# Rework of the kernel's tail: the last MLP-down tile, the final RMS norm, the residual and the output stores

A Trainium2 kernel in Tile, reviewed for correctness before it was run.

## The reference

~~~python
import jax, jax.numpy as jnp
from jax import lax
import numpy as np
D_MODEL = 2048
BATCH = 1
SEQ = 256
DEPTH = 1
DEC_BATCH = 8
DEC_SEQ = 1
PAST_LEN = 2048
PAGE_SIZE = 128
N_BRANCH = 3
BRANCH_WIDTH = D_MODEL // 2
SGU_GROUPS = 8
SGU_CHUNK = 128
SGU_GROUP_WIDTH = BRANCH_WIDTH // SGU_GROUPS
HG_HEADS = 8
HG_DK = BRANCH_WIDTH // HG_HEADS
HG_DV = BRANCH_WIDTH // HG_HEADS
GLA_HEADS = 4
GLA_DK_TOTAL = BRANCH_WIDTH // 2
GLA_DK = GLA_DK_TOTAL // GLA_HEADS
GLA_DV = BRANCH_WIDTH // GLA_HEADS
GLA_RANK = 16
GLA_TAU = 16.0
D_FF = 4 * D_MODEL
REC_CHUNK = 64
EPS = 1e-6
IN_SPLITS = (2 * BRANCH_WIDTH, BRANCH_WIDTH, BRANCH_WIDTH, BRANCH_WIDTH, BRANCH_WIDTH, GLA_DK_TOTAL, GLA_DK_TOTAL, BRANCH_WIDTH, BRANCH_WIDTH, GLA_RANK, N_BRANCH * D_MODEL)
IN_WIDTH = sum(IN_SPLITS)
kernel_name = 'hybrid_sgu_hgrn2_gla_decoder_step'
def rmsnorm(x, g):
    xf = x.astype(jnp.float32)
    y = xf * lax.rsqrt(jnp.mean(xf * xf, axis=-1, keepdims=True) + EPS)
    return (y * g.astype(jnp.float32)).astype(x.dtype)
def layernorm(x, g, b):
    xf = x.astype(jnp.float32)
    mu = jnp.mean(xf, axis=-1, keepdims=True)
    xc = xf - mu
    y = xc * lax.rsqrt(jnp.mean(xc * xc, axis=-1, keepdims=True) + EPS)
    return (y * g.astype(jnp.float32) + b.astype(jnp.float32)).astype(x.dtype)
def head_rmsnorm(o, g):
    y = o * lax.rsqrt(jnp.mean(o * o, axis=-1, keepdims=True) + EPS)
    return y * g.astype(jnp.float32)
def gated_linear_recurrence(q, k, v, log_f, s0):
    B, T, H, _ = q.shape
    dv = v.shape[-1]
    C = min(REC_CHUNK, T)
    n = -(-T // C)
    pad = n * C - T
    def prep(a):
        a = jnp.pad(a.astype(jnp.float32), ((0, 0), (0, pad), (0, 0), (0, 0)))
        return a.reshape(B, n, C, H, a.shape[-1]).transpose(1, 0, 2, 3, 4)
    qs, ks, vs, ls = prep(q), prep(k), prep(v), prep(log_f)
    causal = jnp.tril(jnp.ones((C, C), dtype=bool))[None, :, :, None, None]
    def step(S, inp):
        qc, kc, vc, lc = inp
        b = jnp.cumsum(lc, axis=1)
        diff = b[:, :, None] - b[:, None, :]
        decay = jnp.exp(jnp.where(causal, diff, -jnp.inf))
        att = jnp.einsum('bthd,bshd,btshd->bhts', qc, kc, decay)
        o = jnp.einsum('bhts,bshv->bthv', att, vc) + jnp.einsum('bthd,bhdv->bthv', qc * jnp.exp(b), S)
        b_last = b[:, -1]
        S = jnp.exp(b_last)[..., None] * S + jnp.einsum('bshd,bshv->bhdv', kc * jnp.exp(b_last[:, None] - b), vc)
        return S, o
    S, os_ = lax.scan(step, s0.astype(jnp.float32), (qs, ks, vs, ls))
    o = os_.transpose(1, 0, 2, 3, 4).reshape(B, n * C, H, dv)[:, :T]
    return o, S
def spatial_gating(u, v, w_s, b_s):
    B, T, G, e = v.shape
    n = -(-T // SGU_CHUNK)
    pad = n * SGU_CHUNK - T
    vp = jnp.pad(v, ((0, 0), (0, pad), (0, 0), (0, 0))).reshape(B, n, SGU_CHUNK, G, e)
    mask = jnp.tril(jnp.ones((SGU_CHUNK, SGU_CHUNK), dtype=v.dtype))
    s = jnp.einsum('gnm,bcmge->bcnge', w_s * mask, vp) + b_s.T[:, :, None]
    s = s.reshape(B, n * SGU_CHUNK, G, e)[:, :T]
    return u * s
def hgrn_lower_bounds(hg_lb):
    p = jax.nn.softmax(hg_lb.astype(jnp.float32), axis=0)
    return jnp.maximum(jnp.cumsum(p, axis=0) - p[0:1], 0.0)
def trunk(x, c, s_hg, s_gla, p):
    B, T, _ = x.shape
    lb_all = hgrn_lower_bounds(p['hg_lb'])
    hg_states, gla_states, v_rows = [], [], []
    offsets = [int(o) for o in np.cumsum(IN_SPLITS)[:-1]]
    for l in range(DEPTH):
        mod = jax.nn.silu(c) @ p['w_ada'][l] + p['b_ada'][l]
        sh1, sc1, gt1, sh2, sc2, gt2 = jnp.split(mod[:, None, :], 6, axis=-1)
        h = rmsnorm(x, p['g_pre_mix'][l]) * (1.0 + sc1) + sh1
        z = h @ p['w_in'][l]
        (z_uv, hq, hf, hi, hg, gq, gk, gv, gr, glr, z_gate) = jnp.split(z, offsets, axis=-1)
        uv = jax.nn.gelu(z_uv)
        u, v = jnp.split(uv, 2, axis=-1)
        v = layernorm(v, p['sgu_ln_g'][l], p['sgu_ln_b'][l])
        v_rows.append(v)
        y_a = spatial_gating(u.reshape(B, T, SGU_GROUPS, SGU_GROUP_WIDTH), v.reshape(B, T, SGU_GROUPS, SGU_GROUP_WIDTH), p['sgu_w_s'][l], p['sgu_b_s'][l]).reshape(B, T, BRANCH_WIDTH)
        lb = lb_all[l].reshape(HG_HEADS, HG_DK)
        zf = hf.astype(jnp.float32).reshape(B, T, HG_HEADS, HG_DK)
        log_f = jnp.logaddexp(jnp.log(lb), jnp.log1p(-lb) + jax.nn.log_sigmoid(zf))
        k_hg = (1.0 - lb) * jax.nn.sigmoid(-zf)
        q_hg = jax.nn.silu(hq.astype(jnp.float32)).reshape(B, T, HG_HEADS, HG_DK)
        o_hg, S_hg = gated_linear_recurrence(q_hg, k_hg, hi.reshape(B, T, HG_HEADS, HG_DV), log_f, s_hg[l])
        y_b = (head_rmsnorm(o_hg, p['hg_norm_g'][l]).reshape(B, T, BRANCH_WIDTH) * jax.nn.silu(hg.astype(jnp.float32))).astype(x.dtype)
        log_a = jax.nn.log_sigmoid((glr @ p['gla_w_up'][l] + p['gla_b_up'][l]).astype(jnp.float32)) / GLA_TAU
        q_g = gq.reshape(B, T, GLA_HEADS, GLA_DK)
        k_g = gk.reshape(B, T, GLA_HEADS, GLA_DK).astype(jnp.float32) * (GLA_DK ** -0.5)
        o_g, S_g = gated_linear_recurrence(q_g, k_g, gv.reshape(B, T, GLA_HEADS, GLA_DV), log_a.reshape(B, T, GLA_HEADS, GLA_DK), s_gla[l])
        y_c = (head_rmsnorm(o_g, p['gla_norm_g'][l]).reshape(B, T, BRANCH_WIDTH) * jax.nn.silu(gr.astype(jnp.float32))).astype(x.dtype)
        gates = jax.nn.sigmoid(z_gate).reshape(B, T, N_BRANCH, D_MODEL)
        branches = (y_a, y_b, y_c)
        merged = gates[:, :, 0] * (branches[0] @ p['w_branch'][l, 0])
        for n_b in range(1, N_BRANCH):
            merged = merged + gates[:, :, n_b] * (branches[n_b] @ p['w_branch'][l, n_b])
        out = merged @ p['w_out'][l]
        x = x + gt1 * rmsnorm(out, p['g_post_mix'][l])
        h2 = rmsnorm(x, p['g_pre_mlp'][l]) * (1.0 + sc2) + sh2
        y2 = jnp.square(jax.nn.relu(h2 @ p['w_mlp_up'][l])) @ p['w_mlp_down'][l]
        x = x + gt2 * rmsnorm(y2, p['g_post_mlp'][l])
        hg_states.append(S_hg)
        gla_states.append(S_g)
    return x, jnp.stack(hg_states), jnp.stack(gla_states), jnp.stack(v_rows)
def setup_inputs(seed: int = 0) -> dict:
    key = jax.random.key(seed)
    ks = jax.random.split(key, 32)
    def nrm(k, shape, scale):
        return jax.random.normal(k, shape, jnp.float32) * scale
    def gain(k, shape):
        return 1.0 + 0.1 * jax.random.normal(k, shape, jnp.float32)
    return {
        'x_prompt': nrm(ks[0], (BATCH, SEQ, D_MODEL), 1.0),
        'x_sample': nrm(ks[1], (DEC_BATCH, DEC_SEQ, D_MODEL), 1.0),
        'state_hgrn': nrm(ks[2], (DEPTH, DEC_BATCH, HG_HEADS, HG_DK, HG_DV), 0.5),
        'state_gla': nrm(ks[3], (DEPTH, DEC_BATCH, GLA_HEADS, GLA_DK, GLA_DV), 0.5),
        'c_prompt': nrm(ks[4], (BATCH, D_MODEL), 1.0),
        'c_sample': nrm(ks[5], (DEC_BATCH, D_MODEL), 1.0),
        'w_ada': nrm(ks[6], (DEPTH, D_MODEL, 6 * D_MODEL), 0.5 * D_MODEL ** -0.5),
        'b_ada': nrm(ks[7], (DEPTH, 6 * D_MODEL), 0.01),
        'g_pre_mix': gain(ks[8], (DEPTH, D_MODEL)),
        'g_post_mix': gain(ks[9], (DEPTH, D_MODEL)),
        'g_pre_mlp': gain(ks[10], (DEPTH, D_MODEL)),
        'g_post_mlp': gain(ks[11], (DEPTH, D_MODEL)),
        'w_in': nrm(ks[12], (DEPTH, D_MODEL, IN_WIDTH), D_MODEL ** -0.5),
        'sgu_ln_g': gain(ks[13], (DEPTH, BRANCH_WIDTH)),
        'sgu_ln_b': nrm(ks[14], (DEPTH, BRANCH_WIDTH), 0.01),
        'sgu_w_s': nrm(ks[15], (DEPTH, SGU_GROUPS, SGU_CHUNK, SGU_CHUNK), SGU_CHUNK ** -0.5),
        'sgu_b_s': gain(ks[16], (DEPTH, SGU_GROUPS, SGU_CHUNK)),
        'hg_lb': nrm(ks[17], (DEPTH, BRANCH_WIDTH), 1.0),
        'hg_norm_g': gain(ks[18], (DEPTH, HG_DV)),
        'gla_w_up': nrm(ks[19], (DEPTH, GLA_RANK, GLA_DK_TOTAL), GLA_RANK ** -0.5),
        'gla_b_up': nrm(ks[20], (DEPTH, GLA_DK_TOTAL), 0.1),
        'gla_norm_g': gain(ks[21], (DEPTH, GLA_DV)),
        'w_branch': nrm(ks[22], (DEPTH, N_BRANCH, BRANCH_WIDTH, D_MODEL), BRANCH_WIDTH ** -0.5),
        'w_out': nrm(ks[23], (DEPTH, D_MODEL, D_MODEL), D_MODEL ** -0.5),
        'w_mlp_up': nrm(ks[24], (DEPTH, D_MODEL, D_FF), D_MODEL ** -0.5),
        'w_mlp_down': nrm(ks[25], (DEPTH, D_FF, D_MODEL), D_FF ** -0.5),
    }
def reference(x_prompt, x_sample, state_hgrn, state_gla, c_prompt, c_sample, w_ada, b_ada, g_pre_mix, g_post_mix, g_pre_mlp, g_post_mlp, w_in, sgu_ln_g, sgu_ln_b, sgu_w_s, sgu_b_s, hg_lb, hg_norm_g, gla_w_up, gla_b_up, gla_norm_g, w_branch, w_out, w_mlp_up, w_mlp_down):
    params = {
        'w_ada': w_ada, 'b_ada': b_ada,
        'g_pre_mix': g_pre_mix, 'g_post_mix': g_post_mix,
        'g_pre_mlp': g_pre_mlp, 'g_post_mlp': g_post_mlp,
        'w_in': w_in, 'sgu_ln_g': sgu_ln_g, 'sgu_ln_b': sgu_ln_b,
        'sgu_w_s': sgu_w_s, 'sgu_b_s': sgu_b_s,
        'hg_lb': hg_lb, 'hg_norm_g': hg_norm_g,
        'gla_w_up': gla_w_up, 'gla_b_up': gla_b_up, 'gla_norm_g': gla_norm_g,
        'w_branch': w_branch, 'w_out': w_out,
        'w_mlp_up': w_mlp_up, 'w_mlp_down': w_mlp_down,
    }
    zero_hg = jnp.zeros((DEPTH, BATCH, HG_HEADS, HG_DK, HG_DV), jnp.float32)
    zero_gla = jnp.zeros((DEPTH, BATCH, GLA_HEADS, GLA_DK, GLA_DV), jnp.float32)
    y_prompt, hgrn_prompt, gla_prompt, _ = trunk(x_prompt, c_prompt, zero_hg, zero_gla, params)
    y_sample, hgrn_sample, gla_sample, sgu_v_sample = trunk(x_sample, c_sample, state_hgrn, state_gla, params)
    return (y_prompt, y_sample, hgrn_prompt, gla_prompt, hgrn_sample, gla_sample, sgu_v_sample)
_drawn_inputs = setup_inputs
def setup_inputs(seed=0):
    import zlib
    import numpy as np
    out = dict(_drawn_inputs(seed))
    spreads = {}
    factors = {'sgu_ln_b': 5.788, 'sgu_b_s': 2.796, 'hg_norm_g': 3.735, 'gla_norm_g': 3.447}
    for name, (base, spread) in spreads.items():
        noise = np.random.default_rng([zlib.crc32(name.encode()), seed]).standard_normal(out[name].shape)
        drawn = base * np.exp(spread * noise) if base else spread * noise
        out[name] = __import__('jax').numpy.asarray(drawn.astype(out[name].dtype))
    for name, factor in factors.items():
        out[name] = (out[name] * factor).astype(out[name].dtype)
    return out
~~~

## The kernel before

This version passed the check below.

Parts that the change does not touch are left out, as marked.

~~~python
from contextlib import ExitStack
import concourse.bass as bass
import concourse.tile as tile
from concourse import mybir
from concourse._compat import with_exitstack
F32 = mybir.dt.float32
F32R = mybir.dt.float32r
I32 = mybir.dt.int32
AF = mybir.ActivationFunctionType
ALU = mybir.AluOpType
PSUM = bass.MemoryType.PSUM
DRAM = bass.MemoryType.DRAM
P = 128
D = 2048
KT = D // P
NP = 256
NS = 8
NT = NP + NS
NC = 1 + NS
BW = 1024
FF = 8192
EPS = 1e-6
GLA_TAU = 16.0
GLA_SCALE = 128.0 ** -0.5
LEVELS = (16, 8, 4, 2, 1)
KC = 4
CW = 256
RAW_BUFS = 4
ADA_RAW = 2
SPLIT_BUFS = 6
NBLK = 28
CHUNKS = (2, 2, 4, 4, 4)
RATES = ((1.8, 0.5), (1.6, 0.5), (1.25, 0.5), (1.0, 0.5))
ST_BUFS = 4
VB_BUFS = 2
N_PRE = 6
PRE_AT = (2, 3, 4)
ADA_BATCH = 4
ADA_LEAD = 3
PAIRED = 72
LOAD_AHEAD = 5
SPLIT_AHEAD = 2
N_BRANCH = 3
READY = object()
SLOT_WAIT = 4
HELD_OWED = 1.0
LEVELS_HELD = 3
FETCHED = 3
AGE = 2
ADA_LAND = 4
# ... lines 51 to 59 left out
):
    nc = tc.nc
    V, S, T = nc.vector, nc.scalar, nc.tensor
    cp = ctx.enter_context(tc.tile_pool(name="cp", bufs=1))
    blkp = ctx.enter_context(tc.tile_pool(name="blkp", bufs=NBLK))
    rawp = ctx.enter_context(tc.tile_pool(name="rawp", bufs=RAW_BUFS))
    splp = ctx.enter_context(tc.tile_pool(name="splp", bufs=SPLIT_BUFS))
    tp = ctx.enter_context(tc.tile_pool(name="tp", bufs=2))
    dp = ctx.enter_context(tc.tile_pool(name="dp", bufs=1, space=DRAM))
    pmm = ctx.enter_context(tc.tile_pool(name="pmm", bufs=2, space=PSUM))
    psm = ctx.enter_context(tc.tile_pool(name="psm", bufs=3, space=PSUM))
    pada = ctx.enter_context(tc.tile_pool(name="pada", bufs=1, space=PSUM))
# ... lines 72 to 75 left out
    def blk(shape=None, dt=F32):
        shape = shape or [P, 4, NT]
        return blkp.tile(shape, dt, tag="b", name=nm("b"))
    def sm(shape=None):
        return psm.tile(shape or [P, 512], F32, tag="sm", name=nm("sm"))
    def tmp(shape, tag, bufs=2):
        return tp.tile(shape, F32, tag=tag, name=nm(tag), bufs=bufs)
    def const(shape, name, dt=F32):
        return cp.tile(shape, dt, tag=name, name=name)
    def mul(o, a, b):
        V.tensor_tensor(o, a, b, op=ALU.mult)
    def add(o, a, b):
# ... lines 88 to 155 left out
    nc.gpsimd.memset(eps, EPS)
    def rstd_sqrt(ms, scale, out):
        n, w = out.shape
        xx, aa = tmp([P, 16], "sx")[0:n, 0:w], tmp([P, 16], "sa")[0:n, 0:w]
# ... lines 160 to 173 left out
    xx0 = const([P, 2 + NS], "xx0")
    def norm_rows(x, xs, xsn, r):
        ss = tmp([P, 2, 2], "ss0", 1)
        rr = tmp([P, 2 + NS], "rr0", 1)
# ... lines 178 to 219 left out
    mod = const([P, 6 * KT, NC], "mod")
    def ada_step(acc, k, w, n):
        for j in range(4):
            T.matmul(acc[32 * j:32 * j + 32, 0:n], cT[:, k, :], w[:, n * j:n * j + n], start=k == 0, stop=k == KT - 1)
    def ada_am(acc, n):
        am = tmp([P, 512], "gt")
        S.copy(am[:, 0:n], acc[:, 0:n])
# ... lines 227 to 232 left out
    class Rounds:
# ... lines 234 to 236 left out
        def load(self, place=None):
            r, k = self.todo.pop(0)
            ws = []
            for i in range(2):
                if place or self.ws:
                    w = blk([P, 1024])
                else:
                    w = rawp.tile([P, 1024], F32, tag="araw", name=nm("araw"), bufs=ADA_RAW)
# ... lines 245 to 261 left out
        def steps(self, n=None):
# ... lines 263 to 273 left out
            for r, k, ws in self.ws[:n]:
                if k == 0:
                    self.acc = pada.tile([P, 512], F32, tag="ada", name=nm("ada"))
# ... lines 277 to 322 left out
    def run(gen):
        for _ in gen:
            pass
    def modulate(dst, src, xs, k0, n, A, B, hi, lo):
        d = dst[:, :, NP:NT]
        mul(d, xs[:, k0:k0 + n, :], A[:, k0:k0 + n, 1:NC])
# ... lines 329 to 341 left out
    class First:
        def __init__(self, k0, n):
            self.k0, self.n, self.kn = k0, n, 4 // n
            self.nb = KT // self.kn
            self.acc = pada.tile([P, 512], F32, tag="ada", name=nm("ada"))
# ... lines 347 to 404 left out
    FB = 1024
    NFB = FF // FB
# ... lines 407 to 439 left out
    class Stream:
        def __init__(self, items):
            self.items, self.raw, self.parts, self.at = items, {}, {}, 0
        def load(self, i):
            w, k, n, c0, width = self.items[i]
            if i < PAIRED and n == 4:
# ... lines 446 to 448 left out
                for h in range(2):
                    if spare:
                        t = rawp.tile([P, 2, 2 * width], F32, tag="araw", name=nm("araw"), bufs=ADA_RAW)
                    else:
                        t = rawp.tile([P, 2, 2 * width], F32, tag="raw", name=nm("raw"))
# ... lines 454 to 458 left out
            t = rawp.tile([P, n, width], F32, tag="raw", name=nm("raw"))
            nc.sync.dma_start(t, w[k * P:(k + n) * P, c0:c0 + width].rearrange("(k p) c -> p k c", p=P))
            self.raw[i] = [t[:, 0:n // 2, :], t[:, n // 2:n, :]]
        def split(self, i):
            n, width = self.items[i][2], self.items[i][4]
            h = n // 2
            for raw in self.raw.pop(i):
                hi = splp.tile([P, h, width], F32R, tag="whi", name=nm("whi"))
                lo = splp.tile([P, h, width], F32R, tag="wlo", name=nm("wlo"))
# ... lines 468 to 483 left out
    stream = []
    def granule(w, k0, n, c0, width, accs, xh, xl, k, first, last):
        item, parts = stream[0].next()
        assert item[1:] == (k0 + k, n, c0, width)
# ... lines 488 to 539 left out
    def background():
# ... lines 541 to 545 left out
        wait = max([now[0] + 1 - AGE - x[0] for x in levels + samples] + [0])
        if wait and any(x[1][0].i == 2 for x in samples):
            wait += 2
        if rounds.due() and (wait or now[0] >= rounds.at + rounds.pace) or wait >= SLOT_WAIT:
            slot()
        rounds.tick()
    def new_acc():
        return pmm.tile([P, 2, 512], F32, tag="mm", name=nm("mm"))
    def linear(w, k0, nk, c0, width, xh, xl):
        acc = new_acc()
        kc = min(nk, 1024 // width)
# ... lines 557 to 572 left out
    HQ, HF, HI = ([blk(), blk()] for _ in range(3))
# ... lines 574 to 644 left out
    order.__exit__(None, None, None)
    def to_tokens(vt):
        ps = sm()
        for m in range(2):
# ... lines 649 to 763 left out
    def lower_bounds():
# ... lines 765 to 767 left out
        V.reciprocal(lt[1], lt[0])
        mul(lt[0], lt[0], lt[1])
        sub(lt[1], lt[0], lt[0])
        V.tensor_scalar(lt[1], lt[1], 0.0, None, ALU.max)
# ... lines 772 to 788 left out
    att = const([P, 8, P], "att")
    nc.gpsimd.memset(att, 0.0)
    vs_d = dp.tile([3, 8 * NS, P], F32, tag="vs_d", name="vs_d")
    class Group:
        pass
    def hg_group(i):
        G = Group()
# ... lines 796 to 800 left out
        def gates():
# ... lines 802 to 811 left out
            yield
            mul(G.k, G.k, oml[:, hs].unsqueeze(2).to_broadcast([P, 4, NT]))
            yield
            d = G.g
# ... lines 816 to 828 left out
    def gla_group():
        G = Group()
# ... lines 831 to 833 left out
        wup, lr = wl[:, 0:512], wl[:, 512:512 + NT]
        nc.gpsimd.dma_start(wup, gla_w_up[0])
        for s in range(2):
            z = zin(6144 + s * CW)
            S.copy(pair(G.q, s), z)
        for s in range(2):
            z = zin(6656 + s * CW)
            S.activation(pair(G.k, s), z, AF.Copy, scale=GLA_SCALE)
        z = zin(9216, P)
        S.copy(lr, z[0:16, 0, :])
        for s in range(4):
            z = zin(7168 + s * CW)
            S.copy(pair(G.v[s // 2], s % 2), z)
            ps = sm()
            T.matmul(ps[:, 0:NT], wup[:, s * P:(s + 1) * P], lr, start=True, stop=True)
            V.tensor_scalar(G.g[:, s, :], ps[:, 0:NT], bupT[:, s:s + 1], None, ALU.add)
        G.s_in = lambda b, h, n: state_gla[0, b, h:h + n].rearrange("h k v -> k h v")
# ... lines 851 to 858 left out
    def samples_r(G):
# ... lines 860 to 864 left out
        qm = blk([P, 4, NS, 32])
        mul(qm, q[:, :, NP:NT].unsqueeze(3).to_broadcast([P, 4, NS, 32]),
            delta.rearrange("p (b c) -> p b c", b=NS).unsqueeze(1).to_broadcast([P, 4, NS, 32]))
        steps = [(b, h) for b in range(NS) for h in range(0, 4, nh)]
        ahead, vals = [], []
        def fetch(b, h):
            st = tmp([P, nh, dv], "st", ST_BUFS)
            nc.gpsimd.dma_start(st, G.s_in(b, h, nh))
            ahead.append((st, now[0]))
        def values(b, h):
            v = tmp([P, 4, P], "vbc", VB_BUFS)
            r0 = 4 * nj * b + h * nj
            nc.gpsimd.dma_start(v, vs_d[G.i, r0:r0 + 4, :].partition_broadcast(P))
            vals.append((v.rearrange("p (h j) v -> p h (j v)", h=nh), now[0]))
        for s in steps[0:2]:
# ... lines 880 to 884 left out
        sts = []
        for n, (b, h0) in enumerate(steps):
            if n + 2 < len(steps):
                yield lambda: len(sts) + sum(len(x[3]) for x in samples) <= ST_BUFS - 3
# ... lines 889 to 891 left out
            yield lambda: now[0] >= max(ahead[0][1] + FETCHED, vals[0][1] + FETCHED - 1)
            st, v = ahead.pop(0)[0], vals.pop(0)[0]
            for i in range(nh):
                S.activation(st[:, i, :], st[:, i, :], AF.Copy, scale=fs[:, h0 + i, b:b + 1])
            for i in range(nh):
                V.scalar_tensor_tensor(st[:, i, :], v[:, i, :], k[:, h0 + i, NP + b:NP + b + 1], st[:, i, :], ALU.mult, ALU.add)
            nc.gpsimd.dma_start(G.s_out(b, h0, nh), st)
            sts.append(st)
            if h0 + nh == 4:
                samples.append((now[0], (G, qm, os_), b, sts))
                sts = []
            yield
        yield lambda: not samples
        yield READY
        ss, rr = tmp([P, 1], "sss", 1), tmp([P, 1], "srr", 1)
        S.activation(tmp([P, dv], "vt"), os_, AF.Square, accum_out=ss)
        rstd_small(ss, 1.0 / dv, rr)
        S.activation(os_, os_, AF.Copy, scale=rr)
        G.os = os_
        yield
    def mixer_r(G):
        dv = G.dv
        nj, nh = dv // P, 512 // dv
        W = 4 * dv
# ... lines 916 to 920 left out
        yield 0.2
        nc.gpsimd.dma_start(vs_d[G.i, 0:4 * nj * NS, :], vs)
        def vr(t, h):
            return vb[h // nh][:, t, (h % nh) * dv:(h % nh + 1) * dv]
# ... lines 925 to 931 left out
        a32 = tmp([P, NT], "a32", 1)[:, 0:256].rearrange("p (c t) -> p c t", t=32)
        nc.gpsimd.memset(a32, 0.0)
        def level(li, lhs, rhs):
            def put(ps):
                V.copy_predicated(a32, msk[:, li:li + 1, :].to_broadcast([P, 8, 32]), ps)
            levels.append((now[0], lhs, rhs, 1, put))
        level(5, k, q)
        for li, m in enumerate(LEVELS):
            n = NP // (2 * m)
            yield lambda: len(levels) < LEVELS_HELD
# ... lines 942 to 944 left out
            if m > 1:
                sub(ev, cv, cv[:, :, :, m - 1:m].to_broadcast([P, 4, n, 2 * m]))
                yield
                S.activation(es, es, AF.Exp)
                S.activation(ef, ef, AF.Exp, scale=-1.0)
                yield
                mul(ef, ef, v4(k, 2 * m)[:, :, :, 0:m])
            else:
                sub(es, cv[:, :, :, 1:2], cv[:, :, :, 0:1])
                S.activation(es, es, AF.Exp)
                S.copy(ef, v4(k, 2)[:, :, :, 0:1])
                yield
            mul(es, es, v4(q, 2 * m)[:, :, :, m:2 * m])
            level(li, e, e)
            yield
        for m in (32, 64):
# ... lines 961 to 964 left out
            ef, es = ev[:, :, :, 0:m], ev[:, :, :, m:2 * m]
            mid = cv[:, :, :, m - 1:m].to_broadcast([P, 4, n, m])
            S.activation(es, cv[:, :, :, m:2 * m], AF.Exp)
            sub(ef, mid, cv[:, :, :, 0:m])
            yield
            S.activation(ef, ef, AF.Exp)
            mul(es, es, v4(q, 2 * m)[:, :, :, m:2 * m])
            yield
            mul(ef, ef, v4(k, 2 * m)[:, :, :, 0:m])
            add(cv[:, :, :, m:2 * m], cv[:, :, :, m:2 * m], mid)
            yield
            def put(ps, m=m):
                if m == 32:
                    S.copy(att[0:32, :, 32:64], ps[0:32])
                    S.copy(att[64:96, :, 96:128], ps[64:96])
                else:
                    S.copy(att[0:64, :, 64:128], ps[0:64])
            levels.append((now[0], e, e, m, put))
        cv = v4(c, P)
        yield lambda: len(levels) < 2
        kd, qd = blk([P, 4, NP]), blk([P, 4, P])
        sub(kd.rearrange("p h (n j) -> p h n j", j=P), cv[:, :, :, 127:128].to_broadcast([P, 4, 2, P]), cv)
        S.activation(qd, c[:, :, P:NP], AF.Exp)
        yield
        S.activation(kd, kd, AF.Exp)
        mul(qd, qd, q[:, :, P:NP])
        ft = tmp([P, 4], "ft", 1)
        S.activation(ft.unsqueeze(2), c[:, :, NP - 1:NP], AF.Exp)
        yield
        mul(kd, kd, k[:, :, 0:NP])
        yield READY
        yield READY
        attx = blk([P, 4, P])
        ps = sm([P, 4, P])
        for h in range(4):
            T.matmul(ps[:, h, :], kd[:, h, 0:P], qd[:, h, :], start=True, stop=True)
        yield
        S.copy(attx, ps)
        yield lambda: not levels
        for b in range(4):
            r = slice(32 * b, 32 * b + 32)
            S.copy(att[r, :, r], a32[r])
        yield
        kt = blk([P, 2, 512])
        for hf in range(2):
            ps = sm([P, 4, P])
            for h in range(4):
                T.transpose(ps[:, h, :], kd[:, h, hf * P:(hf + 1) * P], ident)
            S.copy(kt[:, hf, :].rearrange("p (h d) -> p h d", h=4), ps)
            yield
        yield READY
        for h0 in range(0, 4, nh):
            so = blk([P, nh, dv])
            p0, p1 = sm([P, nh, dv]), sm([P, nh, dv])
            for i in range(nh):
                T.matmul(p0[:, i, :], kt[:, 0, (h0 + i) * P:(h0 + i + 1) * P], vr(0, h0 + i), start=True, stop=True)
                T.matmul(p1[:, i, :], kt[:, 1, (h0 + i) * P:(h0 + i + 1) * P], vr(1, h0 + i), start=True, stop=True)
            yield
            for i in range(nh):
                S.activation(so[:, i, :], p0[:, i, :], AF.Copy, scale=ft[:, h0 + i:h0 + i + 1])
            add(so, so, p1)
            nc.gpsimd.dma_start(G.p_out(h0, nh), so)
            yield
        ss = tmp([P, 8], "ss", 1)
        rr = tmp([P, 8], "rr", 1)
        junk = tmp([P, dv], "vt")
        ot = [blk([P, 2, 512]) for _ in range(nj)]
        def at(hf, h):
            return ot[h // nh][:, hf, (h % nh) * dv:(h % nh + 1) * dv]
        for hf in range(2):
            for h0 in range(0, 4, nh):
                ps = sm([P, nh, dv])
                for i in range(nh):
                    h = h0 + i
                    if hf == 0:
                        T.matmul(ps[:, i, :], att[:, 2 * h, :], vr(0, h), start=True, stop=True)
                    else:
                        T.matmul(ps[:, i, :], attx[:, h, :], vr(0, h), start=True, stop=False)
                        T.matmul(ps[:, i, :], att[:, 2 * h + 1, :], vr(1, h), start=False, stop=True)
                yield
                S.copy(ot[h0 // nh][:, hf, :].rearrange("p (h v) -> p h v", h=nh), ps)
                for i in range(nh):
                    h = h0 + i
                    S.activation(junk, at(hf, h), AF.Square, accum_out=ss[:, 4 * hf + h:4 * hf + h + 1])
                yield
        rstd_small(ss, 1.0 / dv, rr)
        yield
        for hf in range(2):
            for h in range(4):
                S.activation(at(hf, h), at(hf, h), AF.Copy, scale=rr[:, 4 * hf + h:4 * hf + h + 1])
            yield
        yield READY
        o = [blk() for _ in range(nj)]
        for j in range(nj):
            for h2 in range(2):
                ps = sm([P, 2, NP])
                for i in range(2):
                    for hf in range(2):
                        T.transpose(ps[:, i, hf * P:(hf + 1) * P], at(hf, 2 * h2 + i)[:, j * P:(j + 1) * P], ident)
                yield 0.2
                S.copy(pair(o[j], h2)[:, :, 0:NP], ps)
                yield 0.6
        G.o = o
    def finish(i):
        bg.drain(gens[i])
        G = Gs[i]
        while not hasattr(G, "os"):
            bs.drain(bs.g[0])
        for j in range(G.dv // P):
            ps = sm([P, P])
            T.transpose(ps, G.os[:, j * P:(j + 1) * P], ident)
            V.tensor_copy(G.o[j][:, :, NP:NT], ps.rearrange("p (h c) -> p h c", h=4)[:, :, 0:NS])
    gens, Gs = [], []
# ... lines 1078 to 1086 left out
    mh, ml = [], []
    def yparts(ys):
        h, l = [], []
        for y in ys:
            a, b = blk(dt=F32R), blk(dt=F32R)
            split(y, a, b)
# ... lines 1093 to 1095 left out
        return tiles(h), tiles(l)
    def branch(n, parts):
        for m in range(8):
            if m == 0:
                yh, yl = parts()
            z = zin(9232 + n * D + m * CW)
            gt = tmp([P, 2, NT], "gt")
            S.activation(gt, z, AF.Tanh, scale=0.5)
            pr = linear(w_branch[0, n], 0, 8, m * CW, CW, yh, yl)
            if n == 0 and m % 2 == 0:
                mg[m // 2] = blk()
            dst = pair(mg[m // 2], m % 2)
            if n == 0:
                V.scalar_tensor_tensor(dst, gt, 1.0, pr, ALU.add, ALU.mult)
            else:
                V.scalar_tensor_tensor(gt, gt, 1.0, pr, ALU.add, ALU.mult)
                add(dst, dst, gt)
            if n == 2 and m % 2 == 1:
                a, b = blk(dt=F32R), blk(dt=F32R)
                S.activation(a, mg[m // 2], AF.Copy, scale=0.5)
# ... lines 1116 to 1118 left out
    def gate_tiles(c0):
        out = [blk(), blk()]
        for s in range(4):
            z = zin(c0 + s * CW)
            gt = pair(out[s // 2], s % 2)
            S.activation(gt, z, AF.Tanh, scale=0.5)
            V.scalar_tensor_tensor(gt, gt, 1.0, z, ALU.add, ALU.mult)
        return out
    def parts_a():
# ... lines 1128 to 1135 left out
    def parts_c(gates):
        finish(2)
        h, l = [], []
        for j, o in enumerate(Gs[2].o):
            for hd in range(4):
                g = gates[hd // 2][:, 2 * (hd % 2) + j, :]
# ... lines 1142 to 1157 left out
    branch(2, lambda: parts_c(gates_c))
    order.__exit__(None, None, None)
    G1 = const([P, KT, NC], "G1")
    mul(G1, mod[:, 2 * KT:3 * KT, :], gpostT.unsqueeze(2).to_broadcast([P, KT, NC]))
    x1 = [[blk([P, 1024]) for _ in range(2)] for _ in range(2)]
    for t in range(2):
        for hf in range(2):
            nc.gpsimd.dma_start(x1[t][hf], x_prompt[0, t * P:(t + 1) * P, hf * 1024:(hf + 1) * 1024])
    sqacc = tmp([P, NT], "a32", 1)
    gs = tmp([P, KT, NS], "gs", 1)
    def gated(m, src, Gv):
        k = 2 * m
        sq = tmp([P, 2, NT], "vt")
        g = tmp([P, 2, NT], "gt")
        if m < 7:
            S.activation(sq, src, AF.Square)
        else:
            S.activation(sq[:, 0, :], src[:, 0, :], AF.Square)
        V.tensor_scalar(g[:, 1, 0:NP], src[:, 1, 0:NP], Gv[:, k + 1, 0:1], None, ALU.mult)
        if m == 7:
            S.activation(sq[:, 1, :], src[:, 1, :], AF.Square)
        S.activation(g[:, 0, 0:NP], src[:, 0, 0:NP], AF.Copy, scale=Gv[:, k, 0:1])
        if m == 0:
            add(sqacc, sq[:, 0, :], sq[:, 1, :])
        else:
            add(sqacc, sqacc, sq[:, 0, :])
            add(sqacc, sqacc, sq[:, 1, :])
        mul(gs[:, k:k + 2, :], src[:, :, NP:NT], Gv[:, k:k + 2, 1:NC])
        return g
    def in_rows(rows, t, m):
        c0 = (m % 4) * CW
        return rows[t][m // 4][:, c0:c0 + CW].rearrange("p (m f) -> p m f", m=2)
    def products(m, t, g, pt):
        V.scalar_tensor_tensor(g[:, 1, 0:CW].rearrange("p (m f) -> p m f", m=2), in_rows(x1, t, m), 1.0, pt[:, t], ALU.mult, ALU.mult,
                               accum_out=sums[:, 0, t, m:m + 1])
    def squares(m, t, g, pt):
        S.activation(g[:, 0, 0:CW].rearrange("p (m f) -> p m f", m=2), pt[:, t], AF.Square, accum_out=sums[:, 1, t, m:m + 1])
    def put_rows(m, pt, rows):
        S.copy(in_rows(rows, 0, m), pt[:, 0])
        V.tensor_copy(in_rows(rows, 1, m), pt[:, 1])
    def block_rows(m, g):
        pt = to_tokens(g)
        for t in range(2):
            products(m, t, g, pt)
        put_rows(m, pt, og)
        for t in range(2):
            squares(m, t, g, pt)
    def norms():
        ps = sm([P, 2 + NS])
        for t in range(2):
            T.matmul(ps[:, t:t + 1], sqacc[:, t * P:(t + 1) * P], ones[:, 0:1], start=True, stop=True)
        T.matmul(ps[:, 2:2 + NS], ones, sqacc[:, NP:NT], start=True, stop=True)
        r = tmp([P, 2 + NS], "nr", 1)
        rstd_sqrt(ps, 1.0 / D, r)
        return r
    order = tc.manual_schedule(engines={mybir.EngineType.PE})
    order.__enter__()
    og = [[blk([P, 1024]) for _ in range(2)] for _ in range(2)]
    mH, mL = tiles(mh), tiles(ml)
# ... lines 1217 to 1219 left out
    for m in range(8):
        if m in PRE_AT:
            n = N_PRE // len(PRE_AT)
            for _ in range(n):
                pre.load(True)
        z = linear(w_out[0], 0, KT, m * CW, CW, mH, mL)
        if m < 7:
            g = gated(m, z, G1)
            later.append((now[0], lambda m=m, g=g: block_rows(m, g)))
        if m == 6:
            S.activation(tmp([P, 1], "srr", 1), sqacc[:, 0:1], AF.Sqrt)
    rounds.drain()
    rounds = pre
    A2 = const([P, KT, NC], "A2")
    V.scalar_tensor_tensor(A2, mod[:, 4 * KT:5 * KT, :], 1.0, gpre2T.unsqueeze(2).to_broadcast([P, KT, NC]), ALU.add, ALU.mult)
    B2 = mod[:, 3 * KT:4 * KT, :]
    order.__exit__(None, None, None)
    order = tc.manual_schedule(engines={mybir.EngineType.PE, mybir.EngineType.DVE, mybir.EngineType.Activation})
    order.__enter__()
    Q = nc.gpsimd
    rounds.steps(2)
    g = gated(7, z, G1)
    sp = tmp([P, 2, KT, NS], "os2", 1)
    Q.tensor_tensor(sp[:, 0], gs, xsT, op=ALU.mult)
    Q.tensor_tensor(sp[:, 1], gs, gs, op=ALU.mult)
    r1 = norms()
    pt = new_acc()
    for t in range(2):
        for i in range(2):
            T.transpose(pt[:, t, i * P:(i + 1) * P], g[:, i, t * P:(t + 1) * P], ident)
    pt = pt[:, :, 0:CW].rearrange("p t (m f) -> p t m f", m=2)
    rounds.steps(1)
    ps = sm([P, 2, KT, NS])
    T.matmul(ps.rearrange("p s k b -> p (s k b)"), ones, sp.rearrange("p s k b -> p (s k b)"), start=True, stop=True)
    for t in range(2):
        squares(7, t, g, pt)
    for t in (0, 1):
        products(7, t, g, pt)
    both = tmp([P, 2, 2 + NS], "fs")
    V.reduce_sum(both[:, :, 2:2 + NS], ps.rearrange("p s k b -> p s b k"), axis=mybir.AxisListType.X)
    V.reduce_sum(both[:, :, 0:2], sums, axis=mybir.AxisListType.X)
    rounds.steps(3)
    d1 = tmp([P, 2, P], "vt")
    for t in range(2):
        S.activation(d1[:, t, :], ident, AF.Copy, scale=r1[:, t:t + 1])
    for t in range(2):
        S.copy(in_rows(og, t, 7), pt[:, t])
    xa = tmp([P, KT, NS], "xsn", 1)
    Q.tensor_tensor(gs, gs, r1[:, 2:2 + NS].unsqueeze(1).to_broadcast([P, KT, NS]), op=ALU.mult)
    Q.tensor_tensor(xsT, xsT, gs, op=ALU.add)
    Q.tensor_tensor(xa, xsT, A2[:, :, 1:NC], op=ALU.mult)
    q = tmp([P, 2 + NS], "rr", 1)
    mul(q, both[:, 1], r1)
    V.scalar_tensor_tensor(q, both[:, 0], 2.0, q, ALU.mult, ALU.add)
    mul(q, q, r1)
    add(q, q, xx0)
    V.tensor_scalar(q, q, 0.0, None, ALU.max)
    r2 = tmp([P, 2 + NS], "rr0", 1)
    rstd_sqrt(q, 1.0 / D, r2)
    dg = tmp([P, 4, P], "gt")
    for t in range(2):
        V.tensor_scalar(dg[:, t, :], ident, r2[:, t:t + 1], None, ALU.mult)
        S.activation(dg[:, 2 + t, :], d1[:, t, :], AF.Copy, scale=r2[:, t:t + 1])
    Q.tensor_tensor(xa, xa, r2[:, 2:2 + NS].unsqueeze(1).to_broadcast([P, KT, NS]), op=ALU.mult)
    Q.tensor_tensor(xa, xa, B2[:, :, 1:NC], op=ALU.add)
    h2h, h2l = [blk(dt=F32R) for _ in range(4)], [blk(dt=F32R) for _ in range(4)]
    def residual(q):
        cs = slice(q % 2 * 512, q % 2 * 512 + 512)
        for t in range(2):
            x = x1[t][q // 2][:, cs]
            V.scalar_tensor_tensor(x, og[t][q // 2][:, cs], r1[:, t:t + 1], x, ALU.mult, ALU.add)
    def quad(q):
        if q > 0:
            rows = [tmp([P, 4, P], "gt") for _ in range(2)]
            for t in range(2):
                S.activation(rows[t].rearrange("p k f -> p (k f)"), x1[t][q // 2][:, q % 2 * 512:q % 2 * 512 + 512], AF.Copy, scale=r2[:, t:t + 1])
        hs, ls = (h[q][:, :, NP:NT] for h in (h2h, h2l))
        Q.tensor_copy(hs, xa[:, 4 * q:4 * q + 4, :])
        Q.tensor_tensor(ls, xa[:, 4 * q:4 * q + 4, :], hs.bitcast(F32), op=ALU.subtract)
        for i2 in range(2):
            if q > 0:
                ps = sm([P, 2, NP])
            vt = tmp([P, 2, NT], "vt")
            for i in range(2):
                c0 = q % 2 * 512 + (2 * i2 + i) * P
                if q == 0:
                    pk = sm([P, NP])
                else:
                    pk = ps[:, i, :]
                for t in range(2):
                    o = pk[:, t * P:(t + 1) * P]
                    if q > 0:
                        T.transpose(o, rows[t][:, 2 * i2 + i, :], ident)
                    else:
                        T.matmul(o, x1[t][0][:, c0:c0 + P], dg[:, t, :], start=True, stop=False)
                        T.matmul(o, og[t][0][:, c0:c0 + P], dg[:, 2 + t, :], start=False, stop=True)
                if q == 0:
                    put_quad(q, i2, i, pk, vt)
            if q > 0:
                for i in range(2):
                    put_quad(q, i2, i, ps[:, i, :], vt)
    def put_quad(q, i2, i, src, vt):
        k = 4 * q + 2 * i2 + i
        if i == 0 and (q == 0 or i2 == 0):
            V.tensor_scalar(vt[:, i, 0:NP], src, A2[:, k, 0:1], B2[:, k, 0:1], ALU.mult, ALU.add)
        else:
            S.activation(vt[:, i, 0:NP], src, AF.Identity, scale=A2[:, k, 0:1], bias=B2[:, k, 0:1])
        if q == 0 or i == 1:
            a = i if q == 0 else 0
            js = slice(2 * i2 + a, 2 * i2 + i + 1)
            split(vt[:, a:i + 1, 0:NP], h2h[q][:, js, 0:NP], h2l[q][:, js, 0:NP])
    quad(0)
    residual(1)
    rate[:] = (0.0, 0.0)
    rounds.pace, rounds.batch = 5, 2
    G2 = const([P, KT, NC], "G2")
    h2H, h2L = tiles(h2h), tiles(h2l)
    def begin_up():
        accs = [new_acc(), new_acc()]
        for k in range(0, KT, 2):
            granule(w_mlp_up[0], 0, 2, 0, 2 * CW, accs, h2H, h2L, k, k == 0, k + 2 == KT)
            if k % 4 == 0 and k + 4 < KT:
                quad(k // 4 + 1)
            elif k + 6 < KT:
                residual(k // 4 + 2)
            elif k + 2 == KT:
                residual(0)
            if k >= 8:
                background()
        return [a[:, :, 0:NT] for a in accs]
    def up(f, zs=()):
        ah, al = [], []
        for m in range(FB // CW):
            z = zs[m] if m < len(zs) else linear(w_mlp_up[0], 0, KT, f * FB + m * CW, CW, h2H, h2L)
            rl = tmp([P, 2, NT], "vt")
            S.activation(rl, z, AF.Relu)
            if m % 2 == 0:
                ah.append(blk(dt=F32R))
                al.append(blk(dt=F32R))
            a, b = pair(ah[-1], m % 2), pair(al[-1], m % 2)
            sq = tmp([P, 2, NT], "gt")
            S.activation(a, rl, AF.Square)
            mul(sq, rl, rl)
            sub(b, sq, a.bitcast(F32))
        return tiles(ah), tiles(al)
    y2 = [blk() for _ in range(4)]
    yt = None
    gs2 = []
    def rows_out(ms):
        for (m, _), pt in zip(ms, [to_tokens(g) for _, g in ms]):
            put_rows(m, pt, yt)
    def down(f, ah, al):
        for m in range(8):
            z = linear(w_mlp_down[0], f * (FB // P), FB // P, m * CW, CW, ah, al)
            dst = pair(y2[m // 2], m % 2)
            if f == 0:
                S.copy(dst, z)
            elif f < NFB - 1 or m < 7:
                add(dst, dst, z)
            else:
                for i in range(2):
                    add(dst[:, i, :], dst[:, i, :], z[:, i, :])
            if f == NFB - 1:
                g = gated(m, dst, G2)
                gs2.append((m, g))
                if m == 7:
                    return g
                if m % 2 or m == 6:
                    later.append((now[0], lambda ms=tuple(gs2): rows_out(ms)))
                    gs2.clear()
    zs = begin_up()
    order.__exit__(None, None, None)
    order = tc.manual_schedule(engines={mybir.EngineType.PE})
    order.__enter__()
    pend = up(0, zs)
    for f in range(NFB):
        nxt = up(f + 1) if f + 1 < NFB else None
        if f == NFB - 1:
            rounds.drain()
            mul(G2, mod[:, 5 * KT:6 * KT, :], gpost2T.unsqueeze(2).to_broadcast([P, KT, NC]))
            yt = [[blk([P, 1024]) for _ in range(2)] for _ in range(2)]
        g = down(f, *pend)
        pend = nxt
    by_pe = [(0, 1, 0), (1, 1, 0), (1, 0, 0)]
    acc = new_acc()
    sums_pe = {}
    def piece(rows, t, hf, c0):
        return rows[t][hf][:, c0:c0 + 512]
    pt = to_tokens(g)
    r3 = norms()
    for i, p in enumerate(by_pe):
        sums_pe[p] = acc[:, i, :] if i < 2 else sm()
        T.matmul(sums_pe[p], ident, piece(x1, *p), start=True, stop=False, skip_group_check=True)
    put_rows(7, pt, yt)
    r3s = r3[:, 2:2 + NS]
    dg = tmp([P, 2, P], "vt")
    for t in range(2):
        S.activation(dg[:, t, :], ident, AF.Copy, scale=r3[:, t:t + 1])
    for p in by_pe:
        T.matmul(sums_pe[p], dg[:, p[0], :], piece(yt, *p), start=False, stop=True, skip_group_check=True)
    for t in range(2):
        for hf in range(2):
            for c0 in (0, 512):
                y = piece(yt, t, hf, c0)
                if (t, hf, c0) in by_pe:
                    S.copy(y, sums_pe[t, hf, c0])
                else:
                    V.scalar_tensor_tensor(y, y, r3[:, t:t + 1], piece(x1, t, hf, c0), ALU.mult, ALU.add)
                eng = nc.sync if c0 else nc.scalar
                eng.dma_start(y_prompt[0, t * P:(t + 1) * P, hf * 1024 + c0:hf * 1024 + c0 + 512], y)
            if t == 0 and hf == 0:
                ys = tmp([P, NS, KT], "sqs", 1)
                mul(gs, gs, r3s.unsqueeze(1).to_broadcast([P, KT, NS]))
                add(ys.rearrange("p b k -> p k b"), gs, xsT)
                ps = sm([P, P])
                T.transpose(ps, ys.rearrange("p b k -> p (b k)"), ident)
                yo = tmp([P, P], "xsn", 1)
                S.copy(yo, ps)
                nc.scalar.dma_start(y_sample.rearrange("b o (k p) -> (b o k) p", p=P), yo)
    order.__exit__(None, None, None)
_INS = ['x_prompt', 'x_sample', 'state_hgrn', 'state_gla', 'c_prompt', 'c_sample', 'w_ada', 'b_ada', 'g_pre_mix', 'g_post_mix', 'g_pre_mlp', 'g_post_mlp', 'w_in', 'sgu_ln_g', 'sgu_ln_b', 'sgu_w_s', 'sgu_b_s', 'hg_lb', 'hg_norm_g', 'gla_w_up', 'gla_b_up', 'gla_norm_g', 'w_branch', 'w_out', 'w_mlp_up', 'w_mlp_down']
_OUTS = [(1, 256, 2048), (8, 1, 2048), (1, 1, 8, 128, 128), (1, 1, 4, 128, 256), (1, 8, 8, 128, 128), (1, 8, 4, 128, 256), (1, 8, 1, 1024)]
def _constants():
    import numpy as np
    c = np.zeros((P, 904), np.float32)
    c[:, 0:128] = np.eye(P)
    c[:, 128:256] = 1.0
    c[:, 256:384] = np.triu(np.ones((P, P)))
    t = np.arange(NT)
    c[:, 384:648] = ((t % 32 != 0) & (t < NP)).astype(np.float32)
    c[:, 648:904] = np.eye(NS, 32).reshape(-1)
    m = np.zeros((P, 6, 32), np.int32)
    s, u = (np.arange(P) % 32)[:, None], np.arange(32)[None, :]
    for i, w in enumerate(LEVELS):
        m[:, i] = (s // (2 * w) == u // (2 * w)) & (s % (2 * w) < w) & (u % (2 * w) >= w)
    m[:, 5] = s == u
    return c, m.reshape(P, -1)
def kernel(**inputs):
    import numpy as _np
    import concourse.bacc as _bacc
    import concourse.tile as _tile
    from concourse import mybir as _mybir
    from concourse.bass_utils import run_bass_kernel_spmd as _run
    nc = _bacc.Bacc("TRN2", target_bir_lowering=False, num_devices=1)
    arrays, args = {}, []
    c, m = _constants()
    given = [(n, inputs[n]) for n in _INS] + [("consts", c), ("masks", m)]
    for name, a in given:
        a = _np.ascontiguousarray(a)
        arrays[f"in_{name}_dram"] = a
        args.append(nc.dram_tensor(f"in_{name}_dram", a.shape, _mybir.dt.from_np(a.dtype), kind="ExternalInput").ap())
    for i, shape in enumerate(_OUTS):
        args.append(nc.dram_tensor(f"out_{i}_dram", shape, _mybir.dt.float32, kind="ExternalOutput").ap())
    with _tile.TileContext(nc) as tc:
        hybrid_step_kernel(tc, *args)
    r = _run(nc, [arrays], core_ids=[0])
    return tuple(r.results[0][f"out_{i}_dram"] for i in range(len(_OUTS)))
~~~

## The change

The last 256-column tile of the MLP down projection leaves `down` and is computed as two 128-column halves, so that squaring, gating and transposing the first half overlap the second half's matmuls. The norm's sum of squares is likewise gathered in two parts in PSUM: one for everything up to feature tile 14, one for tile 15. PE, DVE and Activation run this stretch in a hand-written order. The sample rows' arithmetic moves to GpSimd, and the output pieces are stored in the order in which they become ready.

~~~diff
--- before.py
+++ after.py
@@ -1368,23 +1368,18 @@
     def rows_out(ms):
         for (m, _), pt in zip(ms, [to_tokens(g) for _, g in ms]):
             put_rows(m, pt, yt)
     def down(f, ah, al):
-        for m in range(8):
+        for m in range(8 if f < NFB - 1 else 7):
             z = linear(w_mlp_down[0], f * (FB // P), FB // P, m * CW, CW, ah, al)
             dst = pair(y2[m // 2], m % 2)
             if f == 0:
                 S.copy(dst, z)
-            elif f < NFB - 1 or m < 7:
+            else:
                 add(dst, dst, z)
-            else:
-                for i in range(2):
-                    add(dst[:, i, :], dst[:, i, :], z[:, i, :])
             if f == NFB - 1:
                 g = gated(m, dst, G2)
                 gs2.append((m, g))
-                if m == 7:
-                    return g
                 if m % 2 or m == 6:
                     later.append((now[0], lambda ms=tuple(gs2): rows_out(ms)))
                     gs2.clear()
     zs = begin_up()
@@ -1397,46 +1392,108 @@
         if f == NFB - 1:
             rounds.drain()
             mul(G2, mod[:, 5 * KT:6 * KT, :], gpost2T.unsqueeze(2).to_broadcast([P, KT, NC]))
             yt = [[blk([P, 1024]) for _ in range(2)] for _ in range(2)]
-        g = down(f, *pend)
-        pend = nxt
+        down(f, *pend)
+        if nxt:
+            pend = nxt
+    order.__exit__(None, None, None)
+    order = tc.manual_schedule(engines={mybir.EngineType.PE, mybir.EngineType.DVE, mybir.EngineType.Activation})
+    order.__enter__()
+    Q = nc.gpsimd
     by_pe = [(0, 1, 0), (1, 1, 0), (1, 0, 0)]
-    acc = new_acc()
     sums_pe = {}
     def piece(rows, t, hf, c0):
         return rows[t][hf][:, c0:c0 + 512]
-    pt = to_tokens(g)
-    r3 = norms()
-    for i, p in enumerate(by_pe):
+    z = new_acc()
+    xh, xl = pend
+    s = stream[0]
+    got = [s.parts.pop(s.at), s.parts.pop(s.at + 1)]
+    s.at += 2
+    def products(m, i):
+        o = z[:, m, 0:NT]
+        for j in range(4):
+            a, b = (p[:, j % 2, m * P:(m + 1) * P] for p in got[i][j // 2])
+            T.matmul(o, a, xh(4 * i + j), start=i + j == 0, stop=False)
+            T.matmul(o, a, xl(4 * i + j), start=False, stop=False)
+            T.matmul(o, b, xh(4 * i + j), start=False, stop=i == 1 and j == 3)
+    sq = tmp([P, 2, NT], "vt")
+    g = tmp([P, 2, NT], "gt")
+    def gated_tile(i):
+        k = 14 + i
+        d = y2[3][:, 2 + i, :]
+        add(d, d, z[:, i, 0:NT])
+        S.activation(sq[:, i, :], d, AF.Square)
+        V.tensor_scalar(g[:, i, 0:NP], d[:, 0:NP], G2[:, k, 0:1], None, ALU.mult)
+        mul(gs[:, k:k + 1, :], y2[3][:, 2 + i:3 + i, NP:NT], G2[:, k:k + 1, 1:NC])
+    def rows_tile(i):
+        for t in range(2):
+            T.transpose(pt[:, (2 * i + t) * P:(2 * i + t + 1) * P], g[:, i, t * P:(t + 1) * P], ident)
+    def first_part(i):
+        p = by_pe[i]
         sums_pe[p] = acc[:, i, :] if i < 2 else sm()
         T.matmul(sums_pe[p], ident, piece(x1, *p), start=True, stop=False, skip_group_check=True)
-    put_rows(7, pt, yt)
+    products(0, 0)
+    products(0, 1)
+    gated_tile(0)
+    add(sqacc, sqacc, sq[:, 0, :])
+    while later:
+        later.pop(0)[1]()
+    products(1, 0)
+    pt = sm()
+    rows_tile(0)
+    products(1, 1)
+    ps = sm([P, 2 + NS])
+    def norm_part(v, first):
+        kw = dict(start=first, stop=not first, skip_group_check=True)
+        for t in range(2):
+            T.matmul(ps[:, t:t + 1], v[:, t * P:(t + 1) * P], ones[:, 0:1], **kw)
+        T.matmul(ps[:, 2:2 + NS], ones, v[:, NP:NT], **kw)
+    norm_part(sqacc, True)
+    acc = new_acc()
+    first_part(0)
+    gated_tile(1)
+    norm_part(sq[:, 1, :], False)
+    r3 = tmp([P, 2 + NS], "nr", 1)
+    rstd_sqrt(ps, 1.0 / D, r3)
+    rows_tile(1)
+    first_part(1)
+    first_part(2)
+    pr = pt.rearrange("p (m t f) -> p t m f", m=2, t=2)
+    for t in range(2):
+        S.copy(in_rows(yt, t, 7), pr[:, t])
     r3s = r3[:, 2:2 + NS]
     dg = tmp([P, 2, P], "vt")
     for t in range(2):
         S.activation(dg[:, t, :], ident, AF.Copy, scale=r3[:, t:t + 1])
-    for p in by_pe:
+    ys = tmp([P, NS, KT], "sqs", 1)
+    Q.tensor_tensor(gs, gs, r3s.unsqueeze(1).to_broadcast([P, KT, NS]), op=ALU.mult)
+    Q.tensor_tensor(ys.rearrange("p b k -> p k b"), gs, xsT, op=ALU.add)
+    def put(p):
+        t, hf, c0 = p
+        y = piece(yt, *p)
+        if p in by_pe:
+            S.copy(y, sums_pe[p])
+        else:
+            V.scalar_tensor_tensor(y, y, r3[:, t:t + 1], piece(x1, *p), ALU.mult, ALU.add)
+        eng = nc.scalar if p in by_pe else nc.sync
+        eng.dma_start(y_prompt[0, t * P:(t + 1) * P, hf * 1024 + c0:hf * 1024 + c0 + 512], y)
+    for i, p in enumerate(by_pe):
         T.matmul(sums_pe[p], dg[:, p[0], :], piece(yt, *p), start=False, stop=True, skip_group_check=True)
-    for t in range(2):
-        for hf in range(2):
-            for c0 in (0, 512):
-                y = piece(yt, t, hf, c0)
-                if (t, hf, c0) in by_pe:
-                    S.copy(y, sums_pe[t, hf, c0])
-                else:
-                    V.scalar_tensor_tensor(y, y, r3[:, t:t + 1], piece(x1, t, hf, c0), ALU.mult, ALU.add)
-                eng = nc.sync if c0 else nc.scalar
-                eng.dma_start(y_prompt[0, t * P:(t + 1) * P, hf * 1024 + c0:hf * 1024 + c0 + 512], y)
-            if t == 0 and hf == 0:
-                ys = tmp([P, NS, KT], "sqs", 1)
-                mul(gs, gs, r3s.unsqueeze(1).to_broadcast([P, KT, NS]))
-                add(ys.rearrange("p b k -> p k b"), gs, xsT)
-                ps = sm([P, P])
-                T.transpose(ps, ys.rearrange("p b k -> p (b k)"), ident)
-                yo = tmp([P, P], "xsn", 1)
-                S.copy(yo, ps)
-                nc.scalar.dma_start(y_sample.rearrange("b o (k p) -> (b o k) p", p=P), yo)
+        if i == 1:
+            ps = sm([P, P])
+            T.transpose(ps, ys.rearrange("p b k -> p (b k)"), ident)
+    put((0, 0, 0))
+    put((0, 0, 512))
+    put((0, 1, 0))
+    put((1, 0, 512))
+    put((1, 1, 0))
+    put((0, 1, 512))
+    put((1, 0, 0))
+    put((1, 1, 512))
+    yo = tmp([P, P], "xsn", 1)
+    S.copy(yo, ps)
+    nc.sync.dma_start(y_sample.rearrange("b o (k p) -> (b o k) p", p=P), yo)
     order.__exit__(None, None, None)
 _INS = ['x_prompt', 'x_sample', 'state_hgrn', 'state_gla', 'c_prompt', 'c_sample', 'w_ada', 'b_ada', 'g_pre_mix', 'g_post_mix', 'g_pre_mlp', 'g_post_mlp', 'w_in', 'sgu_ln_g', 'sgu_ln_b', 'sgu_w_s', 'sgu_b_s', 'hg_lb', 'hg_norm_g', 'gla_w_up', 'gla_b_up', 'gla_norm_g', 'w_branch', 'w_out', 'w_mlp_up', 'w_mlp_down']
 _OUTS = [(1, 256, 2048), (8, 1, 2048), (1, 1, 8, 128, 128), (1, 1, 4, 128, 256), (1, 8, 8, 128, 128), (1, 8, 4, 128, 256), (1, 8, 1, 1024)]
 def _constants():
~~~

## The check

The check is the build for the chip, then a run in the instruction-level simulator with its race detector on. The run must end, and the outputs must be finite and agree with the reference within bounds. The ways it can end:

A. it passes
B. a data race: two accesses to the same memory (SBUF, PSUM or DRAM) that nothing orders, a PSUM bank conflict among them
C. a semaphore race: a wait that different increments can meet, or an increment or clear that is not ordered with a wait and can change what the wait sees
D. deadlock or hang: instructions wait on each other for ever, whether the build finds the cycle, the simulator stops, or the run times out
E. NaN or inf turns up in an output or on the way
F. wrong values: finite, but they differ from the reference by more than the check allows
G. a read of memory that was never written or still holds another tile's data, or an access out of bounds
H. the build refuses the kernel: no space, an operand or instruction that the hardware rules do not allow, or a check of the builder such as low-precision accumulation
I. the chip stops the program with an error

## The review, before the run

**Least trusted: `norm_part` and the PSUM written-bits.**

`ps = sm([P, 2 + NS])` is one bank. `norm_part(sqacc, True)` issues three matmuls into it with `start=True, stop=False`: column 0 (t=0), column 1 (t=1), and columns 2..9 (samples). Each output covers all 128 partitions, hence all four quadrants. `norm_part(sq[:, 1, :], False)` then returns to the same columns with `start=False`.

The Trainium skill's "PSUM — Partial Sum Buffer" says that a starting matmul clears the written-bits of the whole 2 KiB bank in the quadrants it writes. A later non-starting matmul adds only where the bit is set and overwrites where it is clear. PE order is fixed here, so the bits can be followed:
- Start of column 0: bit 0 is set.
- Start of column 1: the bank is cleared, leaving only bit 1 set.
- Start of columns 2..9: the bank is cleared, leaving only bits 2..9 set.
- Second pass, columns 0 and 1: the bits are clear, so the partial sums are overwritten.
- Second pass, columns 2..9: the bits are set, so these accumulate correctly.

The PE work between the two passes, `first_part(0)`, writes `acc`, a different bank, and does not restore the bits.

For prompt tokens the sum of squares therefore holds only feature tile 15: 128 of 2048 features, about 1/16 of the true sum. `rstd_sqrt(ps, 1.0 / D, r3)` then gives about 4 times the right scale in `r3[:, 0:2]`. That scale feeds `dg` and every `scalar_tensor_tensor` in `put`, so all of `y_prompt` gets its MLP residual about four times too large. The values stay finite. `y_sample` stays right.

`skip_group_check=True` removes the builder's objection to open groups sharing a bank. The old `norms()` used the same columns safely, because each was a single start-and-stop matmul.

**Checked and found safe**
- `products`: `z[:, 0]` and `z[:, 1]` are separate banks. `start=i + j == 0` is true once per bank, and all 24 matmuls of a half accumulate there. DVE reads bank 0 while PE fills bank 1.
- `by_pe` sums: `acc[:, 0]`, `acc[:, 1]` and one `sm()` are three banks, so their split start/stop is sound.
- `pt`: transposes only, nothing accumulates. Columns `(2*i+t)*P` match `"p (m t f) -> p t m f"`.
- Slots of `sm` (3): the `later` tiles drain first. Then `pt`, `ps` and the third sum take three. The `ys` transpose needs a fourth only after `rstd_sqrt` has freed `ps`.
- Slots of `mm` (2): `z` and `acc`. The slot from m=6 is freed by `add(dst, dst, z)`.
- Tags `vt` and `gt`: two slots each. `dg` takes the slot of tile 6's squares, and `g` takes the other slot beside tile 6's `g`, which the flush of `later` transposes.
- `while later:` completes columns up to tile 6 before any piece is read; tile 7 is written by `S.copy(in_rows(yt, t, 7), pr[:, t])`.
- `pend` survives the last trip through `if nxt`. `xh(4 * i + j)` covers k = 0..7.
- The new `products` shadows the one used by `block_rows`. Those calls must already have run, since `sums` was reduced earlier.
- GpSimd touches only SBUF (`gs`, `r3`, `xsT`, `ys`).
- DMA stores follow their writers through tile dependencies.

**Remaining doubt:** `s.parts.pop(s.at + 1)` needs both last granules already split. `next()` is not shown, but `SPLIT_AHEAD = 2` and six buffers per tag (two per granule, so three granules) fit a current granule plus two ahead.

Chances: A 9%, B 2%, C 1%, D 4%, E 1%, F 77%, G 2%, H 4%, I 0%.

Forecast: F

## The result

The version gave wrong values.

~~~text
output 0 (1, 256, 2048): relative error 8.358e-01 (under 2e-2 is asked for); farthest at (0, 254, 1423): -13.871392250061035 for -2.7795917987823486
output 1 (8, 1, 2048): relative error 4.190e-07 (under 2e-2 is asked for); farthest at (1, 0, 928): 4.4719648361206055 for 4.471967697143555
output 2 (1, 1, 8, 128, 128): relative error 4.051e-06 (under 2e-2 is asked for); farthest at (0, 0, 5, 122, 35): 1.165745496749878 for 1.1657873392105103
output 3 (1, 1, 4, 128, 256): relative error 2.435e-06 (under 2e-2 is asked for); farthest at (0, 0, 2, 18, 144): -1.1485072374343872 for -1.1485141515731812
output 4 (1, 8, 8, 128, 128): relative error 2.717e-06 (under 2e-2 is asked for); farthest at (0, 1, 6, 19, 112): 2.06376314163208 for 2.0637898445129395
output 5 (1, 8, 4, 128, 256): relative error 1.766e-07 (under 2e-2 is asked for); farthest at (0, 5, 2, 49, 129): -0.4742760956287384 for -0.4742772877216339
output 6 (1, 8, 1, 1024): relative error 6.242e-07 (under 2e-2 is asked for); farthest at (0, 6, 0, 911): 2.9486148357391357 for 2.948620557785034
~~~

## The repair

A later version passed the same check. Against the failing version:

~~~diff
--- before.py
+++ after.py
@@ -1436,29 +1436,27 @@
     products(0, 1)
     gated_tile(0)
     add(sqacc, sqacc, sq[:, 0, :])
     while later:
         later.pop(0)[1]()
     products(1, 0)
     pt = sm()
     rows_tile(0)
     products(1, 1)
-    ps = sm([P, 2 + NS])
-    def norm_part(v, first):
-        kw = dict(start=first, stop=not first, skip_group_check=True)
-        for t in range(2):
-            T.matmul(ps[:, t:t + 1], v[:, t * P:(t + 1) * P], ones[:, 0:1], **kw)
-        T.matmul(ps[:, 2:2 + NS], ones, v[:, NP:NT], **kw)
-    norm_part(sqacc, True)
     acc = new_acc()
     first_part(0)
     gated_tile(1)
-    norm_part(sq[:, 1, :], False)
+    ps = sm([P, 2 + NS])
+    for t in range(2):
+        for i, v in enumerate((sqacc, sq[:, 1, :])):
+            T.matmul(ps[:, t:t + 1], v[:, t * P:(t + 1) * P], ones[:, 0:1], start=i == 0, stop=i == 1)
+    for i, v in enumerate((sqacc, sq[:, 1, :])):
+        T.matmul(ps[:, 2:2 + NS], ones, v[:, NP:NT], start=i == 0, stop=i == 1)
     r3 = tmp([P, 2 + NS], "nr", 1)
     rstd_sqrt(ps, 1.0 / D, r3)
     rows_tile(1)
     first_part(1)
     first_part(2)
     pr = pt.rearrange("p (m t f) -> p t m f", m=2, t=2)
     for t in range(2):
         S.copy(in_rows(yt, t, 7), pr[:, t])
     r3s = r3[:, 2:2 + NS]
~~~

## Which parts matter

Each of these was run through the same check:

- only the part of the repair at lines 1455 to 1455 (from `norm_part(sq[:, 1, :], False)`) of the failing version: passed the check

## Why

**The fault.** `ps = sm([P, 2 + NS])` is one PSUM bank that holds three sums: column 0 (prompt tokens 0–127), column 1 (tokens 128–255) and columns 2–9 (the samples). `norm_part(sqacc, True)` opens all three with `start=first` true and `stop=not first` false. `norm_part(sq[:, 1, :], False)` comes back later to add feature tile 15. So three accumulation groups are open at once in one bank, each opened by its own start.

A start clears the written-bits of the whole bank in every quadrant that its output touches. All three outputs span 128 partitions, so each start reaches all four quadrants. PE runs in program order here:

1. Start on column 0: only bit 0 is set.
2. Start on column 1: the bank's bits are cleared, and only bit 1 is set.
3. Start on columns 2–9: the bits are cleared again, and only bits 2–9 are set.
4. `first_part(0)` writes `acc`, which is another bank.
5. Second pass on columns 0 and 1: the bits are clear, so the matmul overwrites and the sum from `sqacc` is lost.
6. Second pass on columns 2–9: the bits are set, so the matmul adds.

**The numbers.** Columns 0 and 1 keep 128 of 2048 features, about 1/16 of the sum, so `r3[:, 0:2]` is about 4 times too large. It scales the whole MLP residual through `dg` and through the `scalar_tensor_tensor` in `put`. At the farthest element, -13.87 against -2.78 fits a residual of about -3.70 taken four times on top of about 0.92. That fits the explanation but does not prove it, since the inner values are not printed.

The pattern across outputs is the stronger sign. Output 0 (`y_prompt`) is off by 8.358e-01. Output 1 (`y_sample`), which uses columns 2–9 of the same bank, is right to 4.190e-07. That fits a bank in which only the group opened last kept its first part.

**The repair.** The new lines put all the norm's matmuls after `gated_tile(1)` in the code. For each column range they run the `sqacc` matmul with start and at once the `sq[:, 1, :]` matmul with stop. Each group closes before the next one starts. A later start still clears the bits of finished columns, but it leaves their data, and nothing adds to them again. This cures the fault; it does not merely hide it.

The run of parts shows that replacing the single line `norm_part(sq[:, 1, :], False)` is enough. In that version the old `ps` and `norm_part(sqacc, True)` remain, but `ps` is then bound to a new tile, so the early pass fills a tile that nobody reads. Deleting those lines is clean-up. The price of the cure is that all but the first of the `sqacc` matmuls now stand in PE order behind a matmul that needs the squares from `gated_tile(1)`.

**What stays open.** The repaired groups also drop `skip_group_check=True`. No run shows whether the builder would have refused the interleaved groups without that argument. The farthest element, token 254, belongs to column 1; the error in column 0 follows from the same steps but is not listed separately.

## On a chip

Yes. The Trainium skill's "PSUM — Partial Sum Buffer" reports as measured on trn2 that a second start in the same bank and quadrant makes the first group's next matmul overwrite its partial sum, with no error raised. The prompt rows would come out wrong in silence; this kernel was not run on a chip.

## The review in hindsight

The review was right in letter and cause. The deciding step was to follow the written-bits matmul by matmul through both calls of `norm_part`, instead of trusting that start on the first pass and none on the second is a correct pair. That also gave the split the result shows: prompt rows wrong, `y_sample` right.

It separated this bank from the `by_pe` sums, which use the same split start and stop but have a bank each, and the repaired version keeps those sums unchanged.

One statement goes beyond the evidence: that `skip_group_check=True` "removes the builder's objection to open groups sharing a bank". Neither the code nor a run shows what the builder says without it. The forecast did not depend on this.

## What to carry to other kernels

When a closed start-and-stop matmul is split so that part of the sum comes later, list every other group in the same bank and quadrants and follow the written-bits through each start. Sums in different columns of one bank and quadrant are not independent while they are open: a later start clears the earlier groups' bits, and their next matmul without start overwrites their first part. Finish each group before starting the next in the same bank and quadrants, give each open group its own bank or quadrants, or, for groups in disjoint columns, start only on the first matmul issued there. An output that is right beside one that is wrong, both fed from the same bank, is a reason to check for this.
